# A change to a kernel

A Trainium2 kernel in raw Bass. Each change is traced through the code before it is run; then its result is given, and at the end why.

## The inputs

From the reference program:

~~~python
D_MODEL = 1024
BATCH = 1
SEQ = 256
DEPTH = 2
CHUNK = 64
Q_BLOCK = 128
N_HEADS = 4
HEAD_DIM = 128
BRANCH_W = N_HEADS * HEAD_DIM
RET_DK = HEAD_DIM
RET_DV = HEAD_DIM
GLA_DK = HEAD_DIM // 2
GLA_DV = HEAD_DIM
GLA_LOWRANK = 16
GLA_TAU = 16.0
FOX_D = HEAD_DIM
N_BRANCH = 3
D_FF = 2816
CONV_W = 3
ROPE_BASE = 10000.0
EPS = 1e-6
IN_SPLITS = (
    N_HEADS * RET_DK, N_HEADS * RET_DK, N_HEADS * RET_DV, N_HEADS * RET_DV,
    N_HEADS * GLA_DK, N_HEADS * GLA_DK, N_HEADS * GLA_DV, GLA_LOWRANK, N_HEADS * GLA_DV,
    N_HEADS * FOX_D, N_HEADS * FOX_D, N_HEADS * FOX_D, N_HEADS,
)
IN_W = sum(IN_SPLITS)
F32 = jnp.float32
D_PLE = 256
N_EVEN = (DEPTH + 1) // 2
N_ODD = DEPTH // 2
A_HEADS = 8
A_KV_HEADS = 2
A_GROUP = A_HEADS // A_KV_HEADS
A_HEAD_DIM = 64
A_WIDTH = A_HEADS * A_HEAD_DIM
A_KV_WIDTH = A_KV_HEADS * A_HEAD_DIM
A_WINDOW = 128
A_PREV_CHUNKS = A_WINDOW // CHUNK
B_WIDTH = 512
B_BLOCKS = 8
B_BLOCK = B_WIDTH // B_BLOCKS
B_CONV = 4
RG_C = 8.0
def setup_inputs(seed=0):
    out = dict(first_inputs(seed))
    for name, value in second_inputs(seed + 1).items():
        if name != "x":
            out[name + "_2"] = value
    return out
def setup_inputs(seed=0):
    import zlib
    import numpy as np
    out = dict(_drawn_inputs(seed))
    spreads = {}
    factors = {'norm1_g': 6.695,
     'norm2_g': 7.818,
     'b_gla_a': 8.0,
     'b_fox_f': 8.0,
     'ret_norm_g': 8.0,
     'gla_norm_g': 8.0,
     'q_norm_g': 8.0,
     'k_norm_g': 8.0,
     'b_mg': 8.0,
     'b_conv': 8.0,
     'ple_bg_2': 8.0,
     'a_sinks_2': 8.0,
     'b_conv_b_2': 4.963,
     'b_ba_2': 64.0,
     'b_bx_2': 49.691,
     'c_norm_g_2': 25.766}
    for name, (base, spread) in spreads.items():
        noise = np.random.default_rng([zlib.crc32(name.encode()), seed]).standard_normal(out[name].shape)
        drawn = base * np.exp(spread * noise) if base else spread * noise
        out[name] = jnp.asarray(drawn.astype(out[name].dtype))
    for name, factor in factors.items():
        out[name] = (out[name] * factor).astype(out[name].dtype)
    return out
~~~

## The kernel

This version passes the check below. Parts that the changes do not touch are left out, as marked.

~~~python
import math
from contextlib import ExitStack
import numpy as np
import concourse.bass as bass
from concourse import mybir
P = 128
T = 256
D = 1024
KD = D // P
DEPTH = 2
FF = 2816
KF = FF // P
HEADS = 4
CH = 64
# ... lines 15 to 25 left out
CUT_TILES = 8
RAW_SLOTS = 3
BASE_SLOTS = 4
EXTRA_SLOTS = (5648, 7696, 13840, 15888)
CUT_SLOTS = BASE_SLOTS + len(EXTRA_SLOTS)
# ... lines 31 to 41 left out
    at = 16 + ADA_STEP * ADA_BESIDE.index(name)
    return range(at, at + ADA_STEP)
def ada_in_gates(m):
    at = 16 + ADA_STEP * (len(ADA_BESIDE) + m // 4)
# ... lines 46 to 118 left out
    out, at = {}, 0
# ... lines 120 to 129 left out
    return sum(w for _, w in table)
def columns(table):
    out, at = {}, 0
# ... lines 133 to 136 left out
class Signal:
# ... lines 138 to 143 left out
    def also(self, *key):
        self.reached[key] = self.value
    def __getitem__(self, key):
        key = key if isinstance(key, tuple) else (key,)
        return self.sem, (self.reached[key] if self.counted else self.reached.get(key, 1))
# ... lines 149 to 153 left out
    def wait_ge(self, *a):
        return self
    def then_inc(self, *a):
        return self
    def matmul(self, *a, **k):
        return self
# ... lines 160 to 185 left out
class Area:
    def __init__(self, work, at=0):
        self.work, self.at = work, at
    def get(self, *shape):
        n = math.prod(shape)
        assert self.at + n <= WORK, (self.at, n)
        a = self.work[:, self.at:self.at + n]
        self.at += n
        if len(shape) == 2:
            a = a.rearrange("p (a b) -> p a b", a=shape[0])
        return a
# ... lines 197 to 206 left out
def weave(main, filler, finished):
    for _ in main:
        finished.add(next(filler, None))
def until(filler, finished, name):
    while name not in finished:
# ... lines 212 to 214 left out
        finished.add(step)
def drive_c(decays, chains, filler, finished):
    weave(decays, filler, finished)
    while "cv4" not in finished:
        next(chains[0], None)
        finished.add(next(filler, None))
    for _ in chains[1]:
        next(chains[0], None)
    for _ in chains[0]:
# ... lines 224 to 232 left out
CONV_C = [("cq", 0), ("cq", 2)] + [(n, m) for n, m, _ in FILL_C if n != "cz"]
# ... lines 234 to 237 left out
def conv_blocks(l):
    first = f"up_first{l}"
    return [((first, 0), (first, 2)) if m == 0 else ((f"up{l}", m), (f"up{l}", KF + m)) for m in range(0, KF, 2)]
def build(nc, ins, out_ap, stages):
# ... lines 242 to 247 left out
    per_load = DMA_TILES // CUT_TILES
    n_loads = len(order) // DMA_TILES
    split_groups = [g for g in range(n_loads * per_load)
                    if any(t is not None and t[3] for t in order[g * CUT_TILES:(g + 1) * CUT_TILES])]
    place = {g: n for n, g in enumerate(split_groups)}
    at_tile = {t[:3]: p for p, t in enumerate(order) if t is not None}
    ends_group = {max(p for p in range(g * CUT_TILES, (g + 1) * CUT_TILES) if order[p] is not None)
# ... lines 255 to 258 left out
    wide |= {f"{n}{l}" for n in ("up_first", "up", "down", "pp", "pg") for l in range(DEPTH)}
    slot_of, prior, used = [], [], [-1] * CUT_SLOTS
    for n, g in enumerate(split_groups):
        name, k = next(t[:2] for t in order[g * CUT_TILES:(g + 1) * CUT_TILES] if t is not None)
# ... lines 263 to 265 left out
        elif name in ("down0", "f1d0", "f1d1") and k >= KF - ahead_of[name]:
            slots = range(BASE_SLOTS, CUT_SLOTS)
        elif "_first" in name and not name.startswith("f1"):
            slots = [*range(BASE_SLOTS), 6, 7]
        slot = min(slots, key=lambda i: used[i])
        slot_of.append(slot)
# ... lines 272 to 275 left out
    def limit(done):
        load = split_groups[done] // per_load if done >= 0 else -1
        raw_next = next((s for s in raw_loads if s > load), n_loads)
        n = done
        while (n + 1 < len(split_groups) and prior[n + 1] <= done
               and split_groups[n + 1] // per_load <= raw_next + RAW_SLOTS - 1):
            n += 1
        return n
    def group_at(sec, k):
        return place[at_tile[sec, k, 0] // CUT_TILES]
    end_of = {}
    for name, nk, ms, how in sections():
        if how == "raw" or (name, nk - 1, ms[-1]) not in at_tile:
            continue
        ms = list(ms)
        last = place[at_tile[name, nk - 1, ms[-1]] // CUT_TILES]
        if how == "k":
            end_of[name, "tokens"] = end_of[name, 0] = end_of[name, 2] = last
        else:
            for i in range(0, len(ms), 2):
                m = ms[min(i + 1, len(ms) - 1)]
                end_of[name, ms[i]] = place[at_tile[name, nk - 1, m] // CUT_TILES]
    ctx = ExitStack()
    with ctx:
        def sb(name, shape, dt=F32):
            return ctx.enter_context(nc.sbuf_tensor(name, shape, dt))
        def semaphore(name):
            return ctx.enter_context(nc.semaphore(name))
        W = Signal(semaphore("weights_multiplied"))
        M = Signal(semaphore("products_done"))
        HI = Signal(semaphore("weights_rounded"))
        LO = Signal(semaphore("weights_remaindered"))
        S = Signal(semaphore("scalar_results"))
        V = Signal(semaphore("vector_results"))
        ADA_DONE = Signal(semaphore("modulations_done"))
        raw_ready = [semaphore(f"raw_ready{i}") for i in range(RAW_SLOTS)]
        s_in, s_x, s_c = semaphore("inputs_ready"), semaphore("x_ready"), semaphore("c_ready")
# ... lines 313 to 320 stand in the diff
        cut_hi = [sb(f"cut_hi{i}", [P, CUT_TILES, P], F32R)[:, :, :] for i in range(BASE_SLOTS)]
        cut_lo = [sb(f"cut_lo{i}", [P, CUT_TILES, P], F32R)[:, :, :] for i in range(BASE_SLOTS)]
        vec = sb("vec", [P, n_vec])
        base = sb("base", [P, widths(BASE)])
        mods = [sb(f"mod{l}", [P, ADA]) for l in range(2)]
        col = sb("col", [P, 64])
        stats = sb("stats", [P, 40])
        with ExitStack() as beneath:
            below = 0
            for i in range(0, len(EXTRA_SLOTS), 2):
                beneath.enter_context(nc.sbuf_tensor(f"beneath{i}", [P, EXTRA_SLOTS[i] - below], F32))
                for j in range(i, i + 2):
                    for c, name in ((cut_hi, "cut_hi"), (cut_lo, "cut_lo")):
                        c.append(beneath.enter_context(nc.sbuf_tensor(f"{name}{BASE_SLOTS + j}", [P, CUT_TILES, P],
# ... lines 335 to 341 stand in the diff
            return base[:, a:a + w]
        def vcol(name, i=0, n=1, rows=P):
            a, _ = vec_at[name]
            return vec[0:rows, a + i:a + i + n]
        eps_col, ln_eps_col, one_col, ln_eps4_col = (col[:, i:i + 1] for i in range(60, 64))
        h_pair = (h_hi[:, :, :], h_lo[:, :, :])
        g_pair = (g_hi[:, :, :], g_lo[:, :, :])
        def part(pair, first, n):
            return pair[0][:, first:first + n, :], pair[1][:, first:first + n, :]
        def two_of(x, m):
            return x[:, m:m + 2, :]
        c_row = work[:, WORK - D:WORK]
        norm = Views()
        norm.y32 = Area(work, 3080).get(2, T)
        ar = Area(work, 9744)
        norm.y0, norm.rows = ar.get(TT, D), ar.get(2, D)
        norm.diag = norm.rows[:, 1, :].rearrange("p (a b) -> p a b", a=KD)
        norm.grow = norm.rows[:, 0, :]
        norm.bn = stats[:, 0:24].rearrange("p (t n s) -> p t n s", t=TT, n=2)
        norm.mean_var = [stats[:, 24 + 2 * t:26 + 2 * t] for t in range(TT)]
        norm.square, norm.std, norm.root, norm.shift = ([stats[:, a + t:a + t + 1] for t in range(TT)]
                                                        for a in (28, 30, 32, 34))
# ... lines 364 to 369 stand in the diff
        ple = Views()
        ar = Area(work)
        ple.sg, ple.row, ple.pt = ar.get(2, 512), ar.get(D)[0:1, :], ar.get(2, T)
        ple.pv = Area(work, 3600).get(TT, D)
        one = Views()
        ar = Area(work)
        one.tab = ar.get(widths(TAB1))
        one.at = columns(TAB1)
        one.wa2 = ar.get(256)
        one_start = ar.at
        one.rq, one.rk, one.rv, one.rg = ar.get(4, T), ar.get(4, T), ar.get(2, 512), ar.get(4, T)
        one.gq, one.gk, one.gv, one.gg = ar.get(2, T), ar.get(2, T), ar.get(2, 512), ar.get(4, T)
        one_end = ar.at
        one.fq, one.fk, one.fv = ar.get(4, T), ar.get(4, T), ar.get(2, 512)
        one.t_a, one.t_b, one.t_c = ar.get(1024), ar.get(1024), ar.get(1536)
        one.rows, one.rows2, one.small = ar.get(T), ar.get(T), ar.get(64)
        kw_next = work[:, one_start:one_start + 3 * 512].rearrange("p (n a t) -> p n a t", n=3, a=2)
        one.kw = [one.gk] + [kw_next[:, n, :, :] for n in range(3)]
        ar = Area(work, one_start)
        one.gates = ar.get(24, T)
        assert ar.at <= one_end
# ... lines 391 to 396 left out
        ar = Area(work)
        ab.bias = heads_of(ar.get(widths(TABA)), A_HEADS)
        ab.wg = ar.get(8, P)
        ab.q, ab.k, ab.v, ab.bg = ar.get(4, T), ar.get(T), ar.get(2, P), ar.get(4, T)
        ab.pad = ar.get(4, T + 3)
        ab.cv, ab.ga, ab.gi = ar.get(4, T), ar.get(4, T), ar.get(4, T)
        ab.S, ab.E, ab.small, ab.sc = ar.get(2048), ar.get(2048), ar.get(64), ar.get(8, 384)
        ab.val = heads_of(ab.S[:, 0:1024])
        cc = Views()
        ar = Area(work)
        cc.tab, cc.at = ar.get(widths(TABC)), columns(TABC)
        cc.q, cc.k, cc.v = (ar.get(8, T) for _ in range(3))
        cc.rows, cc.cols = ar.get(4, T), ar.get(TT, 24)
        cc.buf = [ar.get(10 * 512) for _ in range(2)]
        cc.z_part = ar.get(T)
# ... lines 412 to 439 left out
        for sec, l, n in (("start", 0, 1), ("wo0", 0, 2), ("down0", 1, 1), ("wo1", 1, 2)):
# ... lines 441 to 444 left out
        for sec, (l, i) in LN_SITES.items():
# ... lines 446 to 450 left out
        bank_of = {}
        TABLES = {"one0": 32, "one1": 64, "ab": 96, "c": 112}
        ROWS = {sec: 16 * (n + 1) for n, sec in enumerate(("f1d0", "abo", "f2d0", "f1d1", "cwo", "f2d1"))}
        def tensor(pe):
            users, turn, seen = [None] * 8, [0], [-1]
            def take(key, signal, *freed, at=None):
                i = turn[0] % 8 if at is None else at
                turn[0] += at is None
                if users[i] is not None:
                    pe.wait_ge(*users[i][0][users[i][1]])
                users[i], bank_of[key] = (signal, freed), i
                return psum[i]
            def halves(t):
                return t[:, :].rearrange("p (a t) -> p a t", a=2)
            def tile(sec, k, m, out, pair, first, last, *done):
                p = at_tile[sec, k, m]
                n, i = place[p // CUT_TILES], p % CUT_TILES
                if n > seen[0]:
                    pe.wait_ge(*LO[n])
                    seen[0] = n
                hi, lo = cut_hi[slot_of[n]][:, i, :], cut_lo[slot_of[n]][:, i, :]
                pe.matmul(out, hi, pair[0][:, k, :], start=first, stop=False)
                pe.matmul(out, hi, pair[1][:, k, :], start=False, stop=False)
                third = pe.matmul(out, lo, pair[0][:, k, :], start=False, stop=last)
                if p in ends_group:
                    third.then_inc(*W("group", n))
                    if done:
                        W.also(*done)
                elif done:
                    third.then_inc(*W(*done))
            def project(sec, pair, nk, ms, signal, *freed, operand=None):
                ms = list(ms)
                for i in range(0, len(ms), 2):
                    t = take((sec, ms[i]), signal, *freed, ms[i])
                    for j, m in enumerate(ms[i:i + 2]):
                        for k in range(nk):
# ... lines 487 to 489 left out
                            tile(sec, k, m, halves(t)[:, j, :], pair, k == 0, k == nk - 1, *end)
            def project_early(sec, pair, signals, operand):
                ts = [take((sec, 2 * i), *signals[i]) for i in range(2)]
                for k in range(KD):
                    pe.wait_ge(*operand(k))
                    for m in range(4):
                        end = (sec, m - 1) if k == KD - 1 and m % 2 else ()
                        tile(sec, k, m, halves(ts[m // 2])[:, m % 2, :], pair, k == 0 and m % 2 == 0,
                             k == KD - 1 and m % 2 == 1, *end)
            def project_tokens(sec, pair, n):
                ts = [take((sec, t), S, sec, t) for t in range(TT)]
                for k in range(KD):
                    p = at_tile[sec, k, 0]
                    g, i = place[p // CUT_TILES], p % CUT_TILES
                    if g > seen[0]:
                        pe.wait_ge(*LO[g])
                        seen[0] = g
                    hi, lo = (c[slot_of[g]][:, i:i + n, :].rearrange("p a b -> p (a b)")
                              for c in (cut_hi, cut_lo))
                    for t in range(TT):
                        x_hi, x_lo = (a[:, k, t * P:(t + 1) * P] for a in pair)
                        out = ts[t][:, 0:n * P]
                        pe.matmul(out, x_hi, hi, start=k == 0, stop=False)
                        pe.matmul(out, x_lo, hi, start=False, stop=False)
                        third = pe.matmul(out, x_hi, lo, start=False, stop=k == KD - 1)
                        if t == TT - 1 and p + n - 1 in ends_group:
                            third.then_inc(*W("group", g))
                            if k == KD - 1:
                                W.also(sec, t)
                        elif k == KD - 1:
                            third.then_inc(*W(sec, t))
            def rows_product(sec, pair, nk, operand, first=True):
                acc = {(t, n): take(("acc", sec, t, n), V, "x", sec, t, n) for t in range(TT) for n in range(2)}
                main = nk - ahead_of[sec]
                def products(k, t, n):
                    g = group_at(sec, k)
                    if g > seen[0]:
                        pe.wait_ge(*LO[g])
                        seen[0] = g
                    hi, lo = (c[slot_of[g]][:, 4 * n:4 * n + 4, :].rearrange("p a b -> p (a b)")
# ... lines 530 to 535 left out
                    if k == nk - 1:
                        third.then_inc(*W("acc", sec, t, n))
                        if t and n:
                            W.also("group", g)
                    elif t and n:
                        third.then_inc(*W("group", g))
# ... lines 542 to 600 left out
            def softmax_scores(tag, heads, it, score):
                width, per = P * (it + 1), 4 if it == 0 else 2
                for h0 in range(0, heads, per):
                    t = take((tag, "s", it, h0), V, tag, "s", it, h0)
# ... lines 605 to 609 left out
            def softmax_turned(tag, heads, it, E):
# ... lines 611 to 615 left out
                for i in range(0, len(pieces), 4):
                    t = take((tag, "t", it, i), S, tag, "t", it, i)
# ... lines 618 to 629 left out
            def retention(l):
                pe.wait_ge(s_tab, TABLES[f"one{l}"])
                pe.wait_ge(*S[f"rk{l}", 2])
                for name, x in (("rq", one.rq), ("rk", one.rk)):
                    for h in range(0, 4, 2):
                        t = take(("rot", l, name, h), V, "rot_sin", l, name, h)
# ... lines 636 to 639 left out
                for h in range(4):
                    t = take(("ret_s", l, h), V, "ret_s", l, h)
# ... lines 642 to 652 left out
                for h in range(0, 4, 2):
                    t = take(("ret_c", l, h), S, "ret_c", l, h)
# ... lines 655 to 661 left out
            def gla(l):
                t = take(("gla_z", l), V, "gla_z", l)
                pe.wait_ge(*S[f"small{l}", 0])
                for j in range(2):
                    mm = pe.matmul(halves(t)[:, j, :], one.wa2[32:48, j * P:(j + 1) * P], one.rows[32:48, :],
# ... lines 667 to 671 left out
                for h in range(4):
                    j, lo = h // 2, (h % 2) * 64
                    t = take(("gla_s", l, h), V, "gla_s", l, h)
                    for n in range(4):
                        q = one.gq[lo:lo + 64, j, n * CH:(n + 1) * CH]
                        mm = pe.matmul(t[:, n * CH:(n + 1) * CH], one.kw[n][lo:lo + 64, j, 0:P], q, start=True,
                                       stop=True)
                        if n >= 2:
                            c = T + (n - 2) * CH
                            mm = pe.matmul(t[:, c:c + CH], one.kw[n][lo:lo + 64, j, P:T], q, start=True, stop=True)
# ... lines 682 to 721 left out
            def mixer_one(l):
# ... lines 723 to 732 left out
                for m in range(0, KD, 2):
                    if m == 4:
                        gate_rows(f"wo{l}")
                    for n, name in enumerate(("ret", "gla", "fox")):
                        project(f"br{l}_{n}", part(g_pair, 4 * n, 4), 4, range(m, m + 2), V, "br", l, n,
# ... lines 738 to 740 left out
            def conv_ffn(l):
                for n, (u, g) in enumerate(conv_blocks(l)):
                    if n == 0:
                        project_early(u[0], h_pair, [(S, "conv", l, 0), (V, "val", "up", l, 0)],
                                      lambda k: V["h", f"wo{l}", k])
                    else:
                        block(u, (S, "conv", l, n))
                        block(g, (V, "val", "up", l, n))
                    if n == 9:
                        gate_rows(f"down{l}")
                rows_product(f"down{l}", g_pair, KF, lambda k: V["g", "up", l, k // 2])
                site(f"down{l}")
            def block(at, freed):
                sec, m = at
                t = take((sec, m), *freed)
                for j in range(2):
# ... lines 757 to 769 stand in the diff
                project("ak", h_pair, KD, range(1), S, "ak")
                project_tokens("av", h_pair, 1)
                pe.wait_ge(*S["av", 1])
                def attention():
                    for it in range(TT):
                        def score(h, o, width, it=it):
                            lo = (h // 4) * 64
                            return pe.matmul(o, ab.q[lo:lo + 64, h % 4, it * P:(it + 1) * P], ab.k[lo:lo + 64, 0:width],
                                             start=True, stop=True)
                        yield from softmax_scores("ab", 8, it, score)
                        yield from softmax_turned("ab", 8, it, ab.E)
                    pe.wait_ge(*S["ab", "t", 1, 12])
                    values("ab_v", 8, lambda h, t: ab.v[:, t, :], ab.sc, S, "ab_o")
                    yield
                def recurrence():
# ... lines 785 to 790 left out
                    for w0, name in ((0, "ga"), (4, "gi")):
                        for j in range(0, 4, 2):
                            t = take((name, j), S, name, j)
                            for i in range(2):
                                mm = pe.matmul(halves(t)[:, i, :], ab.wg[:, w0 + j + i, :], ab.cv[:, j + i, :],
# ... lines 796 to 805 left out
            def mixer_c():
                def filling():
                    for name, m, done in FILL_C:
                        block((name, m), (S, "c_z" if name == "cz" else "c_pad", name, m))
# ... lines 810 to 815 left out
                def decays():
                    yield
                    yield
                    t = take("c_cols", S, "c_cols")
# ... lines 820 to 827 left out
                def four(key, fn, *freed):
                    t = take(key, *freed)
# ... lines 830 to 912 left out
            def p_projection(l):
                g = [group_at(f"pp{l}", k) for k in range(2)]
                pe.wait_ge(*V["h", "p", l])
                pe.wait_ge(*LO[g[1]])
                seen[0] = g[1]
                for t in range(TT):
                    for n in range(2):
                        out = take(("pp", l, t, n), S, "pv", l, t, n, at=bank_of["acc", f"f2d{l}", t, n])
                        for k in range(2):
                            hi, lo = (c[slot_of[g[k]]][:, 4 * n:4 * n + 4, :].rearrange("p a b -> p (a b)")
# ... lines 923 to 927 left out
                            if t and n:
                                third.then_inc(*W("group", g[k]))
                        if t and n:
                            W.also("pp", l, t, n)
                        else:
                            third.then_inc(*W("pp", l, t, n))
            def per_layer(l):
# ... lines 935 to 937 left out
                for t in range(TT):
# ... lines 939 to 942 left out
                    for k in range(KD):
# ... lines 944 to 946 left out
                        if g > seen[0]:
                            pe.wait_ge(*LO[g])
                            seen[0] = g
                        x_hi, x_lo = (a[:, k, t * P:(t + 1) * P] for a in g_pair)
                        for n in range(2):
                            hi, lo = (c[slot_of[g]][:, 4 * n:4 * n + 4, :].rearrange("p a b -> p (a b)")
# ... lines 953 to 956 left out
                            if k == KD - 1:
                                third.then_inc(*W("acc", sec, t, n))
                                if t and n:
                                    W.also("group", g)
                            elif t and n:
                                third.then_inc(*W("group", g))
# ... lines 963 to 983 left out
        def scalar(act):
            cut, before = [0], []
            def go(out, in_, f, *key, bias=0.0, scale=1.0):
                act.wait_ge(*S.newest())
                act.activation(out, in_, f, bias=bias, scale=scale).then_inc(*S(*key))
            def round_weights(upto):
                while cut[0] <= min(upto, len(split_groups) - 1):
# ... lines 991 to 993 left out
                    if prior[n] >= 0:
                        act.wait_ge(*W["group", prior[n]])
                    act.activation(cut_hi[slot_of[n]], raw[s % RAW_SLOTS][:, half * CUT_TILES:(half + 1) * CUT_TILES, :],
                                   ACT.Copy).then_inc(*HI(n))
                    cut[0] += 1
            def halves(key):
                return psum[bank_of[key]][:, :].rearrange("p (a t) -> p a t", a=2)
# ... lines 1001 to 1010 left out
            def copy_out(sec, m, out, f=ACT.Copy):
                act.wait_ge(*W[sec, m])
                go(out, halves((sec, m))[:, 0:out.shape[1], :], f, sec, m)
            def tokens_out(sec, out, n):
                for t in range(TT):
                    act.wait_ge(*W[sec, t])
                    go(out[:, t, 0:n], whole((sec, t))[:, 0:n], ACT.Copy, sec, t)
            def evacuate(sec, m):
# ... lines 1019 to 1026 left out
                elif name == "small":
                    act.wait_ge(*W[sec, m])
                    go(one.rows[0:48, :], whole((sec, m))[0:48, 0:T], ACT.Copy, sec, m)
                elif name == "mg":
                    act.wait_ge(*W[sec, m])
# ... lines 1032 to 1048 left out
                elif sec == "cab":
                    act.wait_ge(*W[sec, m])
# ... lines 1051 to 1055 left out
                elif sec == "cz":
                    act.wait_ge(*W[sec, m])
# ... lines 1058 to 1062 left out
            def conv_c(sec, m):
# ... lines 1064 to 1066 left out
                act.wait_ge(*W[sec, m])
# ... lines 1068 to 1074 left out
            def site(sec, nk, between=None):
# ... lines 1076 to 1092 left out
                else:
                    for i in range(4):
                        act.wait_ge(*M["turned", sec, 1, i])
                        go(pair[0][:, 2 * i:2 * i + 2, :], halves(("turn", sec, i)), ACT.Copy, "h_hi", sec, 2 * i + 1)
                if nk:
                    round_weights(limit(group_at(sec, nk - 1)))
            def gate_rows(sec):
                for n in range(2):
                    act.wait_ge(*M["grow", sec, n])
                    go(norm.grow[:, n * 512:(n + 1) * 512], whole(("grow", sec, n)), ACT.Copy, "grow", sec, n)
# ... lines 1103 to 1113 left out
            def values_out(tag, key, o):
                for h in range(0, 4, 2):
                    act.wait_ge(*M[tag, h])
                    go(o[:, h:h + 2, :], halves((tag, h)), ACT.Copy, *key, h)
            def branch_out(name, l, first, o):
                for h in range(0, 4, 2):
                    act.wait_ge(*V["gated", name, l, h])
                    go(g_hi[:, first + h:first + h + 2, :], o[:, h:h + 2, :], ACT.Copy, "hi", name, l, h)
            def softmax_exp(tag, heads, it, S_, E, sc, sink=None):
# ... lines 1123 to 1135 left out
                for i in range(0, len(pieces), 4):
# ... lines 1137 to 1139 left out
                    go(sc[:, h:h + 4, c0:c0 + P], heads_of(whole((tag, "t", it, i))), ACT.Copy, tag, "t", it, i)
# ... lines 1141 to 1146 left out
            def retention(l):
                for _ in range(4):
# ... lines 1149 to 1152 left out
                for h in range(0, 4, 2):
                    act.wait_ge(*M["ret_c", l, h])
                    go(heads_of(one.t_a)[:, h:h + 2, :], halves(("ret_c", l, h)), ACT.Copy, "ret_c", l, h)
# ... lines 1156 to 1183 left out
            def fox(l):
# ... lines 1185 to 1197 left out
                for h in range(0, 4, 2):
                    act.wait_ge(*M[("fox_v", l), h])
                    go(o[:, h:h + 2, :], halves((("fox_v", l), h)), ACT.Copy, "fox_o", l, h)
                    go(g_hi[:, 8 + h:10 + h, :], o[:, h:h + 2, :], ACT.Copy, "hi", "fox", l, h)
# ... lines 1202 to 1206 left out
            def mixer_one(l):
# ... lines 1208 to 1221 left out
                for m in range(0, KD, 2):
                    for n in range(3):
                        round_weights(limit(end_of[f"br{l}_{n}", m] - 2))
# ... lines 1225 to 1227 left out
                    go(g_hi[:, 12 + m:14 + m, :], one.gates[:, m:m + 2, :], ACT.Copy, "hi", "mixed", l, m)
                site(f"wo{l}", KD)
            def conv_ffn(l):
                for n, (u, g) in enumerate(conv_blocks(l)):
                    pd, cv = ffn.pad[n % 2], ffn.con[n % 2]
                    sec, m = u
                    round_weights(limit(end_of[g] - 2))
                    act.wait_ge(*W[u])
                    act.wait_ge(*(V["g", "up", l, n - 2] if n >= 2 else V["conv_zero", l]))
                    go(pd[:, :, 2:T + 2], halves(u), ACT.Copy)
                    for j in range(2):
                        f = 2 * n + j
                        go(cv[:, j, :], halves(u)[:, j, :], ACT.Identity, "conv", l, n,
                           bias=vcol(f"b_conv{l}", f), scale=vcol(f"w_conv{l}", 2 * KF + f))
                    act.wait_ge(*V["conv", l, n])
                    go(cv, cv, ACT.Silu, "u", l, n)
                    round_weights(limit(end_of[g]))
                    act.wait_ge(*V["val", "up", l, n])
# ... lines 1246 to 1260 stand in the diff
                    before_down()
            def mixer_ab():
                come("aq", 0, 2)
                come("ak", 0)
                come("av", "tokens")
                settle()
                def attention():
                    for it in range(TT):
                        yield from softmax_exp("ab", 8, it, ab.S, ab.E, ab.sc, ab.small[:, 16:24])
                    for h in range(0, 8, 2):
                        lo = (h // 4) * 64
                        act.wait_ge(*M["ab_v", h])
                        go(ab.val[lo:lo + 64, h % 4:h % 4 + 2, :], halves(("ab_v", h))[lo:lo + 64, :, :], ACT.Copy,
                           "ab_o", h)
                    for h in range(0, 4, 2):
                        go(g_hi[:, h:h + 2, :], ab.val[:, h:h + 2, :], ACT.Copy, "hi", "ya", h)
                    yield
                def recurrence():
# ... lines 1279 to 1283 left out
                    for name, dst, bias in (("ga", ab.ga, "b_ba"), ("gi", ab.gi, "b_bx")):
                        for j in range(0, 4, 2):
                            act.wait_ge(*M[name, j])
                            for i in range(2):
                                go(dst[:, j + i, :], halves((name, j))[:, i, :], ACT.Sigmoid, name, j,
# ... lines 1289 to 1300 left out
                    for h in range(0, 4, 2):
                        go(g_hi[:, 4 + h:6 + h, :], ab.cv[:, h:h + 2, :], ACT.Copy, "hi", "yb", h)
# ... lines 1303 to 1307 left out
            def mixer_c():
# ... lines 1309 to 1317 left out
                def decays():
# ... lines 1319 to 1330 left out
                    go(cc.cols, whole("c_cols")[:, 0:48].rearrange("p (a w) -> p a w", a=TT), ACT.Copy, "c_cols")
                    yield
                def chain(half):
# ... lines 1334 to 1345 left out
                    for t in range(TT):
# ... lines 1347 to 1350 left out
                        go(v.vt, heads_of(whole(("c_vt", c))), ACT.Copy, "c_vt", c)
# ... lines 1352 to 1356 left out
                        go(v.X, heads_of(whole(("c_X", c))), ACT.Copy, "c_X", c)
                        yield
                        for n in range(1, LEVELS):
# ... lines 1360 to 1362 left out
                            go(v.T1, heads_of(whole(("c_T", c, n))), ACT.Copy, "c_T", c, n)
# ... lines 1364 to 1366 left out
                        go(v.T1, heads_of(whole(("c_n", c))), ACT.Copy, "c_n", c)
                        yield
                        if t == 0:
                            act.wait_ge(*M["c_kt", half])
                            act.wait_ge(*V["c_xt", c, LEVELS - 1])
                            go(v.U, heads_of(whole(("c_kt", half))), ACT.Copy, "c_kt", half)
                            act.wait_ge(*M["c_st", half])
                            go(v.st, heads_of(whole(("c_st", half))), ACT.Copy, "c_st", half)
                        act.wait_ge(*M["c_o", c])
                        go(cc.q[:, v.hs, tk], heads_of(whole(("c_o", c))), ACT.Copy, "c_o", c)
# ... lines 1377 to 1380 left out
                    for j in range(v.h0, v.h0 + 4, 2):
                        act.wait_ge(*V["c_gated", j])
                        go(g_hi[:, j:j + 2, :], cc.q[:, j:j + 2, :], ACT.Copy, "hi", "co", j)
# ... lines 1384 to 1387 left out
            def p_split(l):
                act.wait_ge(s_p, 32 * l + 16)
                act.wait_ge(*W[ffn_blocks(2, l)[-1][1]])
                go(h_hi[:, 0:2, :], ple.pt, ACT.Copy, "hi", "p", l)
            def p_out(l, i):
                t, n = divmod(i, 2)
                act.wait_ge(*W["pp", l, t, n])
                go(ple.pv[:, t, n * 512:(n + 1) * 512], whole(("pp", l, t, n)), ACT.Copy, "pv", l, t, n)
            def per_layer(l):
                sec = f"pg{l}"
                round_weights(limit(group_at(f"pp{l}", 1)))
                for t in range(TT):
                    for n in range(2):
                        act.wait_ge(*W["acc", sec, t, n])
# ... lines 1402 to 1404 left out
                if l + 1 < DEPTH:
                    site(sec, 0)
                    round_weights(limit(group_at(sec, KD - 1)))
            act.wait_ge(s_c, 16)
            act.activation(c_row, c_row, ACT.Silu).then_inc(*S("c_act"))
# ... lines 1410 to 1429 left out
        def vector(dve):
            cut, before = [0], []
            def tt(out, a, b, op, *key):
                dve.wait_ge(*V.newest())
                dve.tensor_tensor(out, a, b, op).then_inc(*V(*key))
# ... lines 1435 to 1449 left out
            def scan(out, a, b, *key):
                dve.wait_ge(*V.newest())
                dve.tensor_tensor_scan(out, a, b, 0.0, ALU.mult, ALU.add).then_inc(*V(*key))
# ... lines 1453 to 1458 left out
            def cut_weights(upto):
                while cut[0] <= min(upto, len(split_groups) - 1):
                    n = cut[0]
                    s, half = divmod(split_groups[n], per_load)
                    dve.wait_ge(*HI[n])
                    dve.tensor_tensor(cut_lo[slot_of[n]],
                                      raw[s % RAW_SLOTS][:, half * CUT_TILES:(half + 1) * CUT_TILES, :],
                                      cut_hi[slot_of[n]].bitcast(F32), ALU.subtract).then_inc(*LO(n))
                    cut[0] += 1
            def modulate(l, blocks):
                for m in blocks:
# ... lines 1470 to 1477 left out
                    dve.tensor_tensor_reduce(out=w, in0=w, in1=c_row, scale=1.0, scalar=0.0, op0=ALU.mult,
                                             op1=ALU.add, accum_out=mods[l][:, m:m + 1]).then_inc(*ADA_DONE(l, m))
# ... lines 1480 to 1487 left out
            def halves(key):
                return psum[bank_of[key]][:, :].rearrange("p (a t) -> p a t", a=2)
# ... lines 1490 to 1527 left out
            def site(sec, nk):
                if nk:
                    cut_weights(limit(group_at(sec, nk - ahead_of[sec] - 1)))
                for t in range(TT):
                    for n in range(2):
                        part_x = x_tok[:, t, n * 512:(n + 1) * 512]
                        if nk:
                            bank = whole(("acc", sec, t, n))
                            dve.wait_ge(*W["acc", sec, t, n])
# ... lines 1537 to 1558 left out
            def features(sec, pair):
                if sec not in eps_of:
                    for k in range(1, KD, 2):
                        dve.wait_ge(*S["h_hi", sec, k])
# ... lines 1563 to 1566 left out
                for k in range(KD + 1):
# ... lines 1568 to 1571 left out
                    if k:
                        dve.wait_ge(*S["h_hi", sec, k - 1])
# ... lines 1574 to 1589 left out
            def gated(name, l, gain, gate, first):
                o = heads_of(one.t_a)
                for h in range(0, 4, 2):
# ... lines 1593 to 1597 left out
                    dve.wait_ge(*S["hi", name, l, h])
# ... lines 1599 to 1634 left out
            def retention(l):
                t1 = heads_of(one.t_a)
                dve.wait_ge(s_tab, TABLES[f"one{l}"])
                for name, x, s in (("rq", one.rq, 1.0), ("rk", one.rk, P ** -0.5)):
                    for h in range(0, 4, 2):
                        dve.wait_ge(*M["rot", l, name, h])
                        stt(t1[:, h:h + 2, :], halves(("rot", l, name, h)), s, bc(C1("sin"), 2), ALU.mult, ALU.mult,
                            "rot_sin", l, name, h)
                        stt(x[:, h:h + 2, :], x[:, h:h + 2, :], s, bc(C1("cos"), 2), ALU.mult, ALU.mult)
                        tt(x[:, h:h + 2, :], x[:, h:h + 2, :], t1[:, h:h + 2, :], ALU.add, "rot", l, name, h)
# ... lines 1645 to 1658 left out
            def gla(l):
# ... lines 1660 to 1662 left out
                for j in range(2):
                    ts(la[:, j, :], halves(("gla_z", l))[:, j, :], vcol(f"b_gla{l}", j), ALU.add, "gla_z", l)
# ... lines 1665 to 1693 left out
            def fox(l):
                lf, t1 = one.t_a[0:4, 0:T], one.t_a[0:4, T:2 * T]
                cum, ncum = one.rows[0:4, :], one.rows2[0:4, :]
                ts(lf, one.rows[0:4, :], vcol(f"b_fox{l}", rows=4), ALU.add, "fox_z", l)
# ... lines 1698 to 1702 left out
                for name, x, g, s in (("fq", one.fq, f"q_g{l}", P ** -0.5), ("fk", one.fk, f"k_g{l}", 1.0)):
                    yield from head_norm((name, l))
                    for h in range(0, 4, 2):
                        dve.wait_ge(*M["hn", (name, l), h])
                        stt(x[:, h:h + 2, :], x[:, h:h + 2, :], vcol(g), halves(("hn", (name, l), h)), ALU.mult,
# ... lines 1708 to 1716 left out
                for h in range(0, 4, 2):
                    dve.wait_ge(*S["hi", "fox", l, h])
# ... lines 1719 to 1725 left out
            def mixer_one(l):
# ... lines 1727 to 1744 left out
                for m in range(0, KD, 2):
                    for n in range(3):
                        sec = f"br{l}_{n}"
                        cut_weights(limit(end_of[sec, m] - 2))
                        dve.wait_ge(*W[sec, m])
                        acc, own = (one.gates[:, i * KD + m:i * KD + m + 2, :] for i in (0, n))
                        tt(own, halves((sec, m)), own, ALU.mult, "br", l, n, m)
                        if n:
                            tt(acc, acc, own, ALU.add, "acc", l, m)
                    dve.wait_ge(*S["hi", "mixed", l, m])
                    remainder(g_lo[:, 12 + m:14 + m, :], acc, g_hi[:, 12 + m:14 + m, :], "mixed", l, m)
                site(f"wo{l}", KD)
            def conv_ffn(l):
                for n in range(2):
                    fill(ffn.pad[n][:, :, 0:2], 0.0, "conv_zero", l)
                blocks = conv_blocks(l)
                for n, (u, g) in enumerate(blocks):
                    pd, cv = ffn.pad[n % 2], ffn.con[n % 2]
                    cut_weights(limit(end_of[g] - 2))
                    dve.wait_ge(*S["conv", l, n])
                    for j in range(2):
                        f = 2 * n + j
                        stt(cv[:, j, :], pd[:, j, 1:T + 1], vcol(f"w_conv{l}", KF + f), cv[:, j, :], ALU.mult, ALU.add)
                        stt(cv[:, j, :], pd[:, j, 0:T], vcol(f"w_conv{l}", f), cv[:, j, :], ALU.mult, ALU.add,
                            "conv", l, n)
                    if l + 1 < DEPTH:
                        modulate(l + 1, ada_in_ffn(l, 2 * n))
                    if n == 8:
                        diagonal(f"down{l}")
                    cut_weights(limit(end_of[g]))
                    dve.wait_ge(*W[g])
                    dve.wait_ge(*S["u", l, n])
                    tt(ffn.cval[n % 2], cv, halves(g), ALU.mult, "val", "up", l, n)
                    dve.wait_ge(*S["hi", "up", l, n])
                    remainder(g_lo[:, 2 * n:2 * n + 2, :], ffn.cval[n % 2], g_hi[:, 2 * n:2 * n + 2, :],
                              "g", "up", l, n)
# ... lines 1781 to 1793 stand in the diff
                    before_down()
            def mixer_ab():
                fill(ab.pad[:, :, 0:3], 0.0, "ab_zero")
                come("aq", 0, 2)
                come("ak", 0)
                come("av", "tokens")
                settle()
                dve.wait_ge(s_tab, TABLES["ab"])
                def attention():
                    for it in range(TT):
                        yield from softmax("ab", 8, it, lambda h0, per, w: ab.bias[:, h0:h0 + per, T - w:T], 64 ** -0.5,
                                           ab.S, ab.E, ab.small, vcol("sinks", 0, 8))
                    for h in range(0, 4, 2):
                        dve.wait_ge(*S["hi", "ya", h])
                        remainder(g_lo[:, h:h + 2, :], ab.val[:, h:h + 2, :], g_hi[:, h:h + 2, :], "ya", h)
                    yield
                def recurrence():
# ... lines 1811 to 1817 left out
                    for j in range(4):
                        ts(cv[:, j, :], ab.pad[:, j, 0:T], vcol("b_conv_w", j), ALU.mult, s2=vcol("b_conv_b", j),
                           op1=ALU.add)
                        for t in range(1, 4):
                            stt(cv[:, j, :], ab.pad[:, j, t:t + T], vcol("b_conv_w", 4 * t + j), cv[:, j, :],
                                ALU.mult, ALU.add, "ab_cv")
# ... lines 1824 to 1827 left out
                    ts(s_, y, 2.0, ALU.add)
# ... lines 1829 to 1832 left out
                    for n in range(17, 0, -2):
                        tt(acc, acc, s2, ALU.mult)
                        ts(acc, acc, 2.0 / n, ALU.add)
                    tt(acc, acc, s_, ALU.mult)
                    ts(y, vcol("b_lam", 0, 4), -1.0, ALU.mult, s2=0.0, op1=ALU.max)
                    tt(acc, acc, y, ALU.add)
# ... lines 1839 to 1845 left out
                    ts(cv, th, 1.0, ALU.add)
# ... lines 1847 to 1853 left out
                    for h in range(0, 4, 2):
                        dve.wait_ge(*S["hi", "yb", h])
# ... lines 1856 to 1861 left out
            def mixer_c():
# ... lines 1863 to 1873 left out
                def decays():
# ... lines 1875 to 1878 left out
                    tt(g_, g_, t1, ALU.add)
# ... lines 1880 to 1892 left out
                def chain(half):
                    v = chains[half]
                    h0, hs = v.h0, v.hs
                    for name, x, s in (("cq", cc.q, P ** -0.5), ("ck", cc.k, 1.0)):
# ... lines 1897 to 1900 left out
                        for j in range(0, 4, 2):
                            dve.wait_ge(*M["hn", (name, half), j])
                            xs = two_of(x, h0 + j)
                            stt(xs, xs, s, halves(("hn", (name, half), j)), ALU.mult, ALU.mult, "hn", (name, half), j)
# ... lines 1905 to 1908 left out
                    for t in range(TT):
# ... lines 1910 to 1923 left out
                        tt(v.dec, four("c_diff", c), bc(CC("causal_t"), 4), ALU.add, "c_dec", c)
# ... lines 1925 to 1955 left out
                    for j in range(0, 4, 2):
                        o, z = two_of(cc.q, h0 + j), v.sq[:, j:j + 2, :]
                        hi, lo = (g[:, 8 + h0 + j:10 + h0 + j, :].bitcast(F32) for g in (g_hi, g_lo))
# ... lines 1959 to 1963 left out
                        dve.wait_ge(*S["hi", "co", h0 + j])
# ... lines 1965 to 1969 left out
            def p_split(l):
                dve.wait_ge(*S["hi", "p", l])
# ... lines 1972 to 2038 left out
        def sync(sp):
            sp.dma_start(c_row, ins["c_row"]).then_inc(s_c, 16)
            for s in range(n_loads):
                if s >= RAW_SLOTS:
                    free = s - RAW_SLOTS
                    tiles = [t for t in order[free * DMA_TILES:(free + 1) * DMA_TILES] if t is not None]
                    if tiles[-1][3]:
                        sp.wait_ge(*LO[max(place[g] for g in range(free * per_load, (free + 1) * per_load)
# ... lines 2047 to 2058 left out
        block = ctx.enter_context(nc.Block())
        @block.tensor
        def _(e):
            tensor(e)
        @block.scalar
        def _(e):
            scalar(e)
        @block.vector
        def _(e):
            vector(e)
        @block.gpsimd
        def _(e):
            gpsimd(e)
        @block.sync
        def _(e):
            sync(e)
def pack_vectors(i):
    at, n = vector_columns()
# ... lines 2077 to 2140 left out
def pack_stream(i):
    order, mats = weight_order(), matrices(i)
    out = np.zeros((len(order) // DMA_TILES, P, DMA_TILES, P), np.float32)
    for n, t in enumerate(order):
        if t is not None:
            name, k, m, split = t
            block = mats[name][k * P:(k + 1) * P, m * P:(m + 1) * P]
# ... lines 2148 to 2155 left out
def tables():
# ... lines 2157 to 2168 left out
    for jt in range(TT):
        key, qs = jt * P + i[:, None], t[None, jt * P:]
        seen = key // CH <= qs // CH
        at = slice(0, T) if jt == 0 else slice(T, 384)
# ... lines 2173 to 2235 left out
~~~

## The check

Each version is built for the chip and then run in the instruction-level simulator with its race detector on. The run must end, and the outputs must be finite and agree with the reference within bounds. A version can fail by a data race, a semaphore race, a deadlock, NaN or inf, wrong values, a read of memory that it has not written, or a refusal by the build. The simulator fills memory that was never written with NaN and refuses most reads of bytes that still belong to an earlier tile.

## Change 1, to the kernel above

~~~diff
--- before.py
+++ after.py
@@ -313,8 +313,8 @@
         s_tab, s_out = semaphore("tables_ready"), semaphore("output_written")
         s_rows, s_p = semaphore("norm_rows_ready"), semaphore("p_ready")
         x_tok = sb("x_tok", [P, TT, D])
-        h_hi = sb("h_hi", [P, KD, T], F32R)
-        h_lo = sb("h_lo", [P, KD, T], F32R)
+        h_both = sb("h_both", [P, 2, KD, T], F32R)
+        h_hi, h_lo = h_both[:, 0, :, :], h_both[:, 1, :, :]
         g_hi = sb("g_hi", [P, KF, T], F32R)
         g_lo = sb("g_lo", [P, KF, T], F32R)
         raw = [sb(f"raw{i}", [P, DMA_TILES, P]) for i in range(RAW_SLOTS)]
@@ -335,7 +335,8 @@
                                                                       F32R))[:, :, :])
                 below = EXTRA_SLOTS[i + 1] + 2 * CUT_TILES * P
         work = sb("work", [P, WORK])
-        psum = [ctx.enter_context(nc.psum_tensor(f"psum{i}", [P, 512], F32)) for i in range(8)]
+        all_psum = ctx.enter_context(nc.psum_tensor("psum", [P, 8, 512], F32))
+        psum = [all_psum[:, i, :] for i in range(8)]
         base_at = columns(BASE)
         def B(name):
             a, w = base_at[name]
@@ -364,6 +365,8 @@
         ffn = Views()
         ar = Area(work)
         ffn.silu, ffn.val = [ar.get(2, T) for _ in range(2)], [ar.get(2, T) for _ in range(2)]
+        ar = Area(work, 3600)
+        ffn.gate, ffn.rest = ar.get(2, T), [ar.get(2, T) for _ in range(2)]
         ar = Area(work)
         ffn.pad = [ar.get(2, T + 2) for _ in range(2)]
         ffn.con, ffn.cval = [ar.get(2, T) for _ in range(2)], [ar.get(2, T) for _ in range(2)]
@@ -757,13 +760,33 @@
                     for k in range(KD):
                         end = (sec, m) if k == KD - 1 and j else ()
                         tile(sec, k, m + j, halves(t)[:, j, :], h_pair, k == 0, k == KD - 1, *end)
+            def wide_block(at, freed):
+                sec, m = at
+                if turn[0] % 2:
+                    take((sec, m, "none"), *freed)
+                for j in range(2):
+                    t = take((sec, m, j), *freed)
+                    for k in range(KD):
+                        n, i = place[at_tile[sec, k, m + j] // CUT_TILES], at_tile[sec, k, m + j] % CUT_TILES
+                        if n > seen[0]:
+                            pe.wait_ge(*LO[n])
+                            seen[0] = n
+                        hi, lo = cut_hi[slot_of[n]][:, i, :], cut_lo[slot_of[n]][:, i, :]
+                        pe.matmul(halves(t), hi, h_both[:, :, k, :], start=k == 0, stop=False)
+                        second = pe.matmul(t[:, 0:T], lo, h_hi[:, k, :], start=False, stop=k == KD - 1)
+                        if at_tile[sec, k, m + j] in ends_group:
+                            second.then_inc(*W("group", n))
+                            if k == KD - 1 and j:
+                                W.also(sec, m)
+                        elif k == KD - 1 and j:
+                            second.then_inc(*W(sec, m))
             def swiglu(f, l, ready):
                 for n, (g, u) in enumerate(ffn_blocks(f, l)):
                     if n == 0:
                         project_early(g[0], h_pair, [(S, "silu", f, l, 0), (V, "val", f, l, 0)], ready)
                     else:
-                        block(g, (S, "silu", f, l, n))
-                        block(u, (V, "val", f, l, n))
+                        wide_block(g, (V, "gate", f, l, n))
+                        wide_block(u, (V, "up", f, l, n))
                 rows_product(f"f{f}d{l}", g_pair, KF, lambda k: V["g", f, l, k // 2])
             def mixer_ab():
                 project_early("aq", h_pair, [(S, "aq", 0), (S, "aq", 2)], lambda k: V["h", "f1d0", k])
@@ -1246,15 +1269,28 @@
                     go(g_hi[:, 2 * n:2 * n + 2, :], ffn.cval[n % 2], ACT.Copy, "hi", "up", l, n)
                 gate_rows(f"down{l}")
                 site(f"down{l}", KF)
+            def rest(at):
+                i = bank_of[(*at, 0)]
+                return all_psum[:, i:i + 2, T:2 * T]
             def swiglu(f, l, before_down=None):
                 blocks = ffn_blocks(f, l)
                 for n, (g, u) in enumerate(blocks):
                     round_weights(limit(end_of[u] - 2))
                     act.wait_ge(*W[g])
+                    if n:
+                        if n >= 2:
+                            act.wait_ge(*V["gate", f, l, n - 1])
+                        go(ffn.rest[0], rest(g), ACT.Copy, "gate_rest", f, l, n)
+                        act.wait_ge(*V["gate", f, l, n])
                     if n >= 2:
                         act.wait_ge(*V["val", f, l, n - 2])
-                    go(ffn.silu[n % 2], halves(g), ACT.Silu, "silu", f, l, n)
+                    go(ffn.silu[n % 2], ffn.gate if n else halves(g), ACT.Silu, "silu", f, l, n)
                     round_weights(limit(end_of[u]))
+                    if n:
+                        act.wait_ge(*W[u])
+                        if n >= 2:
+                            act.wait_ge(*V["up", f, l, n - 1])
+                        go(ffn.rest[1], rest(u), ACT.Copy, "up_rest", f, l, n)
                     act.wait_ge(*V["val", f, l, n])
                     go(g_hi[:, 2 * n:2 * n + 2, :], ffn.val[n % 2], ACT.Copy, "hi", f, l, n)
                 if before_down is not None:
@@ -1781,13 +1817,28 @@
                 if l + 1 < DEPTH:
                     modulated(l + 1, 0, 16)
                 site(f"down{l}", KF)
+            def main(at):
+                i = bank_of[(*at, 0)]
+                return all_psum[:, i:i + 2, 0:T]
             def swiglu(f, l, before_down=None):
                 blocks = ffn_blocks(f, l)
                 for n, (g, u) in enumerate(blocks):
+                    if n:
+                        cut_weights(limit(end_of[u] - 2))
+                        dve.wait_ge(*S["gate_rest", f, l, n])
+                        tt(ffn.gate, main(g), ffn.rest[0], ALU.add, "gate", f, l, n)
                     cut_weights(limit(end_of[u]))
-                    dve.wait_ge(*W[u])
-                    dve.wait_ge(*S["silu", f, l, n])
-                    tt(ffn.val[n % 2], ffn.silu[n % 2], halves(u), ALU.mult, "val", f, l, n)
+                    if n:
+                        dve.wait_ge(*S["up_rest", f, l, n])
+                        if n >= 2:
+                            dve.wait_ge(*S["hi", f, l, n - 2])
+                        tt(ffn.val[n % 2], main(u), ffn.rest[1], ALU.add, "up", f, l, n)
+                        dve.wait_ge(*S["silu", f, l, n])
+                        tt(ffn.val[n % 2], ffn.silu[n % 2], ffn.val[n % 2], ALU.mult, "val", f, l, n)
+                    else:
+                        dve.wait_ge(*W[u])
+                        dve.wait_ge(*S["silu", f, l, n])
+                        tt(ffn.val[n % 2], ffn.silu[n % 2], halves(u), ALU.mult, "val", f, l, n)
                     dve.wait_ge(*S["hi", f, l, n])
                     remainder(g_lo[:, 2 * n:2 * n + 2, :], ffn.val[n % 2], g_hi[:, 2 * n:2 * n + 2, :], "g", f, l, n)
                 if before_down is not None:
~~~

### Trace

1. Hunks in order.
   - 313: `h_hi`, `h_lo` become views of `h_both` [P, 2, KD, T] in SBUF.
   - 335: eight PSUM tensors become one `all_psum` [P, 8, 512]; `psum[i]` is a slice of it.
   - 364: `ffn.gate`, `ffn.rest` are placed in `work` from column 3600.
   - 757 (TensorE): `wide_block`, two banks per block, used for n >= 1; signals W, V, LO.
   - 1246 (ScalarE): `rest(at)`, new copies `gate_rest`, `up_rest`, new waits on V and `W[u]`.
   - 1781 (VectorE): `main(at)`, new adds `gate` and `up`, in-place product, an extra `cut_weights`.

2. `h_both`. The byte count is unchanged: 2·8·256 words against two tensors of 8·256. The views are 3-D, so `h_hi[:, k, :]` and `h_pair` index as before. `h_both[:, :, k, :]` has shape [P, 2, 256] with an outer step of 2048 words, and dim 0 alone carries the partitions. It streams 512 columns, the Trainium skill's maximum for a moving operand.

3. `all_psum` occupies 8·512·4 = 16 KiB per partition, the whole PSUM, as eight tensors of 2 KiB did. `psum[i]` starts at a bank boundary. `halves(t)` slices `t[:, :]` and rearranges to [P, 2, 256] inside one bank. Each matmul therefore stays in one bank.

4. Arithmetic of `wide_block`. `pe.matmul(halves(t), hi, h_both[:, :, k, :], start=k == 0, stop=False)` puts hi·h_hi in columns 0:256 and hi·h_lo in 256:512. `second` adds lo·h_hi to columns 0:256 with `start=False`. At k = 0 the first matmul clears the bank's bits and overwrites all 512 columns; everything later finds the bits set and adds. Right-hand columns never see `stop=True`: does that matter? The PSUM page of the Trainium skill measures `last_mm` as having no effect, and `second` at k = 7 carries a stop in the same bank. Main plus rest equals the three old products.

5. Are j = 0 and j = 1 in adjacent banks? `if turn[0] % 2: take((sec, m, "none"), *freed)` makes the counter even. Suppose it is 5 before `project_early`: that takes 5 and 6, leaving 7; block 1 spends bank 7 as "none", takes 0, 1 for g and 2, 3 for u. Block 2 takes 4, 5 and 6, 7. Block 3 takes 0, 1 again. An even start never exceeds 6, so `i:i + 2` ends at 8 at most. `bank_of[(*at, 0)]` is (sec, m, 0), exactly the key `take((sec, m, j), ...)` records. The "none" bank's next user waits on V "gate", which is produced.

6. Bank release. Block 3's g must wait for block 1's `V["gate", f, l, 1]`. Does that cover ScalarE's read of the same two banks? VectorE does `dve.wait_ge(*S["gate_rest", f, l, n])` before the add that increments "gate", so both reads precede it. For u, "up" follows `S["up_rest", ...]` likewise. Covered.

7. Bank collisions. ScalarE reads `rest(g)` after `W[g]`, which is signalled on j = 1, k = 7, the block's last matmul; the skill says matmuls complete in program order, so j = 0 is done too. VectorE reads `main(g)` only after `gate_rest`. While ScalarE reads `rest(u)`, VectorE can be reading `main(g)` of another pair, never the same bank. TensorE meanwhile writes other pairs, or waits as in step 6.

8. W counts. At a group's end `second.then_inc(*W("group", n))`, with `W.also(sec, m)` if the block ends there; otherwise `W(sec, m)`. Each block is 16 tiles, two groups at most of 8 if aligned; the j-then-k order is that of `block`, so every group end still increments once. ScalarE's `W[g]` and `W[u]` find their keys.

9. New operands. `all_psum[:, i:i + 2, T:2 * T]` reads two banks in one instruction, which the advanced page of the Trainium skill allows on trn2. `tt(ffn.gate, main(g), ffn.rest[0], ...)` has one PSUM input and one SBUF input, within the one-PSUM-input limit. All shapes are [P, 2, 256], and the outputs are fp32 in SBUF.

10. Space in `work`. `gate` is 3600–4112, `rest` 4112–4624 and 4624–5136. `silu` and `val` end at 2048, `norm.y32` spans 3080–3592, and the first extra slot starts at 5648. So no live cut slot or norm view overlaps. `ple.pv` (3600–5648) and `ab.q`, `ab.k`, `ab.v`, `ab.bg` (3072–5632) do overlap.
   - `ple.pv` is written after `W["pp", ...]`; that product uses banks freed by V "x" of f2d, after VectorE has finished swiglu's adds. ScalarE's own silu read of `ffn.gate` is earlier in ScalarE's completion chain, since `go` waits `S.newest()`.
   - `ab.*` is written after products of h from f1d0, and last used before abo. ScalarE's first write here, at n = 1, follows `W[g]`, which needs that site's h.
   The table-loading lines for gpsimd are left out, so their extents cannot be tested; they begin at column 0, under `silu`.

11. Reuse of the three buffers. `rest[0]` at n = 2 waits V "gate" 1, the last reader; n = 1 has no earlier reader in this swiglu. `rest[1]` waits V "up" n-1. Is `ffn.gate` overwritten while ScalarE's silu n-1 reads it? The add for n waits on `gate_rest` n, whose `go` first waited `S.newest()`, after silu n-1 completed. `ffn.val[n % 2]`: "up" waits `S["hi", f, l, n - 2]`, and VectorE's own remainder n-2 is complete, because `tt` waits `V.newest()`. The in-place product also waits newest, so it reads the finished "up".

12. Deadlock, trip n = 1. ScalarE: round to `limit(end_of[u] - 2)`, wait `W[g]`, copy, wait gate 1, silu, round to `limit(end_of[u])`, wait `W[u]`, copy, wait val 1, hi. VectorE: cut to `limit(end_of[u] - 2)`, wait gate_rest, add, cut to `limit(end_of[u])`, wait up_rest, add, wait silu, product, wait hi. With two groups for u, `end_of[u] - 2` is the end of g, so TensorE has g's LO before either engine blocks on g. Besides the load of its tiles into `raw`, every rounding of group n waits only on a group no later than the `limit` argument, whose LO VectorE can produce in that same call.

13. Trip n = 6: ScalarE additionally waits gate 5, val 4, up 5, all already behind VectorE's step to n = 6. VectorE waits hi 4, already passed. Trip n = 10: `rows_product` then takes four banks last used by g9 and u9 or neighbours, freed by gate and up of trips that VectorE completes without the down product. The p work waits on `W[ffn_blocks(2, l)[-1][1]]`, still recorded, and overwrites h only after that last block. No cycle appears.

14. First block. n = 0 still uses `project_early`, `halves(g)`, `halves(u)`, and its freed keys S "silu" 0 and V "val" 0 still exist. It waits every `operand(k)`, so all eight k of h_hi and h_lo are written before `wide_block` reads h_both.

15. Weighing. No fault follows from the printed lines. The riskiest new access is the paired-bank read `all_psum[:, i:i + 2, T:2 * T]`; it is closed by the parity `take` and by V "gate"/"up" following the ScalarE copies. Second is `work` 3600–5136, closed by the W and V chain except for the unseen table loads. The forecast is a pass.

Verdict before the run: it passes the check (chance of passing: 84 in 100).

### Result

The version passed the check. It also gave the right result on a Trainium2 chip.

## Why change 1 passed

A near version failed with a data race:

~~~text
RaceCondition: Single-core race (core 0)
WRITE(work) without proper synchronization with prior op WRITE(work) that updates p_ready to 16, but this WRITE only waited on p_ready >= 0. The prior op is SDMA packets on SWDGE queue 0 (qPoolDynamic) engines 0,1,2,3,4,5,6,7,8,9,10,11,12,13,14,15 (#11 on engine 0).
Prior Instruction I-24301 :  PL DMACopy wait:S[vector_results]>=738 out=[dt.float32@work_set+2048:[[19900, 128], [1, 512]]] in=[dt.float32@in_p0_set:[[512, 128], [1, 512]]] queue=qPoolDynamic mode=Copy oob_is_err=True cce_op=AluOpType.bypass single_packet=False ant_dge_precooked=False  update:S[p_ready]+=16
[cut]
~~~

From that version to this one:

~~~diff
--- before.py
+++ after.py
@@ -366,4 +366,5 @@
         ar = Area(work)
         ffn.silu, ffn.val = [ar.get(2, T) for _ in range(2)], [ar.get(2, T) for _ in range(2)]
+        ar = Area(work, 3600)
         ffn.gate, ffn.rest = ar.get(2, T), [ar.get(2, T) for _ in range(2)]
         ar = Area(work)
~~~

The easiest place to break was the column range of the new buffers in `work`. `ple.sg` takes 2·512 columns and `ple.row` 1024, so `ple.pt` is 2048–2560. `ffn.silu` and `ffn.val` take 4·512, ending at 2048 as well. ScalarE's `p_split` waits on `s_p`, then on the last up block's `W`, and only then copies `ple.pt`, so the loaded p must survive through the second swiglu.

The line `ar = Area(work, 3600)` puts `ffn.gate` at 3600–4112 and `ffn.rest` up to 5136, above `ple.pt` and above `norm.y32` (3080–3592). `ple.pv`, one of the views that do share those columns, is filled only after the down product.

The near version lacks that line, so `ffn.gate` is 2048–2560. Its message names I-24301, a load from `in_p0` to `work_set+2048`, 512 columns: exactly `ple.pt`. The later write waited for `p_ready >= 0`. The message does not name it; likely it is VectorE's `tt(ffn.gate, main(g), ffn.rest[0], ...)`, which waits on no `s_p`. The deciding rule comes from code and message: a later write to bytes that a DMA writes must be ordered behind that DMA's completion, which here `p_ready` signals.

The trace in hindsight. The forecast was right. Steps 6, 11 and 12 carry it: bank release, buffer reuse and progress. Step 10 gives the right columns, 3600–5136, but tests `norm.y32`, `ple.pv` and `ab.*` and omits `ple.pt` (2048–2560), the neighbour that the base of 3600 avoids. It also leaves out the `one.*` and `cc.*` views, which run from column 0 past 5136 and so share those columns. Its doubt about "table loads" misses the p load. Step 7 is false in "VectorE can be reading `main(g)` of another pair": ScalarE waits `V["gate", f, l, n]` before copying `rest(u)`, and the next `main(g)` waits for the next `gate_rest`, so no `main(g)` read is in flight then. The `ab.*` columns in step 10 and the group alignment in steps 8 and 12 rest on left-out lines. The pass settles, for the simulator, the table-load doubt; the chip run gave the right result too.

To carry over. When new scratch buffers are carved from a shared work area, list every view at those columns, including one that a DMA fills early for a later phase, and check that each new write misses it, or is ordered before that DMA, or comes after the last read of what it loaded; waiting on the DMA's semaphore alone would end the race but still overwrite data that is yet to be read.
